# A change to a kernel

A Trainium2 kernel in raw Bass. Each change is traced through the code before it is run; then its result is given, and at the end why.

## The inputs

From the reference program:

~~~python
D_MODEL = 1024
BATCH = 1
SEQ = 512
DEPTH = 2
N_HEADS = 16
HEAD_DIM = D_MODEL // N_HEADS
HD = N_HEADS * HEAD_DIM
D_FF = ((8 * D_MODEL + 3 * 256 - 1) // (3 * 256)) * 256
PLE_DIM = 256
BLOCK_Q = 128
N_A = DEPTH // 2
N_B = DEPTH - N_A
EPS = 1e-6
DEPTH_2 = 1
N_MEM = 256
HEAD_DIM_2 = 64
A_HEADS = 8
A_WIDTH = A_HEADS * HEAD_DIM_2
IDX_HEADS = 4
IDX_DIM = 64
TOPK_MAX = 256
B_HEADS = 4
B_VDIM = 2 * HEAD_DIM_2
B_WIDTH = B_HEADS * B_VDIM
MIX_WIDTH = A_WIDTH + B_WIDTH
IN_SIZES = (A_WIDTH, HEAD_DIM_2, HEAD_DIM_2, IDX_HEADS * IDX_DIM, IDX_DIM, IDX_HEADS,
            2 * B_HEADS * HEAD_DIM_2, 2 * B_HEADS * HEAD_DIM_2, B_WIDTH)
IN_COLS = sum(IN_SIZES)
X_HEADS = 4
X_HEAD_DIM = D_MODEL // X_HEADS
D_FF_2 = 2816
CONV_W = 3
ROPE_THETA = 10000.0
Q_BLOCK = 128
_drawn_inputs = setup_inputs
def setup_inputs(seed=0):
    out = dict(first_inputs(seed))
    for name, value in second_inputs(seed + 1).items():
        if name != "x":
            out[name + "_2"] = value
    return out
def setup_inputs(seed=0):
    import zlib
    import numpy as np
    out = dict(_drawn_inputs(seed))
    spreads = {}
    factors = {'shared_b_f': 4.101,
     'shared_k_norm_g': 5.271,
     'fox_q_norm_g': 4.603,
     'ple_norm_g': 5.512,
     'g_mix_2': 3.166,
     'g_qa_2': 8.0,
     'g_ka_2': 8.0,
     'g_qb_2': 7.504,
     'g_kb_2': 7.589,
     'lam_k1_2': 8.0,
     'g_xattn_2': 8.0,
     'g_mem_2': 8.0,
     'g_xq_2': 8.0,
     'g_xk_2': 8.0,
     'g_ffn_2': 4.751,
     'conv_b_2': 6.436}
    for name, (base, spread) in spreads.items():
        noise = np.random.default_rng([zlib.crc32(name.encode()), seed]).standard_normal(out[name].shape)
        drawn = base * np.exp(spread * noise) if base else spread * noise
        out[name] = __import__('jax').numpy.asarray(drawn.astype(out[name].dtype))
    for name, factor in factors.items():
        out[name] = (out[name] * factor).astype(out[name].dtype)
    return out
~~~

## The kernel

This version passes the check below. Parts that the changes do not touch are left out, as marked.

~~~python
from contextlib import ExitStack
import numpy as np
import concourse.bass as bass
from concourse import mybir
F32 = mybir.dt.float32
F32R = mybir.dt.float32r
I32 = mybir.dt.int32
ALU = mybir.AluOpType
ACT = mybir.ActivationFunctionType
AX = mybir.AxisListType
P = 128
S = 512
# ... lines 13 to 16 left out
HD = 64
PAIRS = HEADS // 2
FF = 2816
FT = FF // P
# ... lines 21 to 25 left out
STAGES = 4
# ... lines 27 to 31 left out
CAUSAL = sum(WIDTH)
GROUPS = [(0, 512, (0,)), (512, 512, (1, 3)), (1024, 256, (2,))]
NG = len(GROUPS)
# ... lines 35 to 41 left out
U_DIFF = U_IDX + 5
# ... lines 43 to 49 left out
UNITS = U_FFN2 + 3 * FT
class Signal:
    def __init__(self, semaphore, base=0):
        self.sem, self.base = semaphore, base
    def at(self, n):
        return self.sem, self.base + n
def at_least(engine, signal, n):
    if not isinstance(n, int) or n > 0:
        engine.wait_ge(*signal.at(n))
# ... lines 59 to 64 left out
def build_program(nc, W, XT, PT, MEMT, POS, INVF, GAINS, HGAINS, XGAINS, BF, LAM, CONV, OUT):
    with ExitStack() as ctx:
        low = (nc.sbuf_base + 63) // 64 * 64
        place, place_used = [low], {}
# ... lines 69 to 74 left out
        def sem(name):
            return Signal(ctx.enter_context(nc.semaphore(name)))
        used = {}
        def again(name, count):
            semaphore, base = used[name] if name in used else (ctx.enter_context(nc.semaphore(name)), 0)
            used[name] = semaphore, base + count
            return Signal(semaphore, base)
# ... lines 82 to 87 left out
        hgains = sb("hgains", [P, 6], F32)
# ... lines 89 to 91 left out
        rstd = sb("rstd", [P, S], F32)
# ... lines 93 to 101 left out
        before = sb("before", [P, P], F32)
# ... lines 103 to 109 left out
        tmp_a = sb("tmp_a", [P, 2, S], F32)
# ... lines 111 to 113 left out
        ple_in = sb("ple_in", [P, 2, S], F32)
# ... lines 115 to 117 left out
        def area(name, shape, dt):
            size = 4 * int(np.prod(shape[1:]))
            t = nc.alloc_sbuf_tensor_at(name, shape, dt, offset=areas[0])
            areas[0] += (size + 63) // 64 * 64
            return t
        bank = ctx.enter_context(nc.psum_tensor("bank", [P, 8, S], F32))
        w_loaded = [sem(f"w_loaded{k}") for k in range(STAGES)]
# ... lines 125 to 133 left out
        def _(sp):
            sp.dma_start(gains[:], GAINS).then_inc(gains_loaded.sem, 16)
            for g in range(2):
                x = slice(g * DT // 2, (g + 1) * DT // 2)
                sp.dma_start(hT[:, x], XT[:, x]).then_inc(x_loaded[g].sem, 16)
                for u in range(2 * g, 2 * g + 2):
                    sp.dma_start(stage[:, u], W[u]).then_inc(w_loaded[u].sem, 16)
            sp.dma_start(hgains[:], HGAINS).then_inc(small_loaded.sem, 16)
# ... lines 142 to 148 stand in the diff
                                 ).then_inc(w_loaded[k].sem, 16)
        @block.gpsimd
        def _(pool):
# ... lines 152 to 165 left out
            nc.gpsimd.memset(head_ones[0:HD, 0:HD], 1.0).then_inc(consts_made.sem, 1)
            nc.gpsimd.memset(head_ones[HD:P, HD:P], 1.0).then_inc(consts_made.sem, 1)
# ... lines 168 to 177 left out
            def split(u, k):
                slot = k % SLOTS
                at_least(pool, unit_done, u - SLOTS + 1)
                pool.wait_ge(*w_loaded[k].at(u // STAGES * 16 + 16 if isinstance(u, int) else 4 * u - 4 * k + 16))
                pool.sem_inc(pool_turns.sem, 1)
                nc.gpsimd.tensor_scalar(w_hi[:, slot], stage[:, k], 1.0, 1.0, ALU.mult, ALU.mult
                                        ).then_inc(w_hi_done.sem, 1)
                pool.wait_ge(*w_hi_done.at(u + 1))
                nc.gpsimd.tensor_tensor(w_lo[:, slot], stage[:, k], w_hi[:, slot].bitcast(F32),
# ... lines 187 to 193 stand in the diff
        @block.scalar
        def _(act):
            act.wait_ge(*consts_made.at(8))
            nc.scalar.copy(ident_r[:], ident[:]).then_inc(consts_cast.sem, 1)
            nc.scalar.copy(ones_r[:], ones[:]).then_inc(consts_cast.sem, 1)
            nc.scalar.copy(mask_kq[:], square[:, 0:P]).then_inc(consts_cast.sem, 1)
            nc.scalar.copy(mask_kq_strict[:], square[:, P:2 * P]).then_inc(consts_cast.sem, 1)
            nc.scalar.copy(mask_qk[:], square[:, 2 * P:3 * P]).then_inc(consts_cast.sem, 1)
            nc.scalar.copy(neg_upto[:], square[:, 3 * P:]).then_inc(consts_cast.sem, 1)
            nc.scalar.copy(neg_ones[:], neg_ones_f).then_inc(consts_cast.sem, 1)
# ... lines 204 to 207 left out
        class Operand:
# ... lines 209 to 233 left out
            def on_dve(self, dve, c):
# ... lines 235 to 242 left out
                nc.vector.tensor_tensor(sumsq[:], sumsq[:], square[:], ALU.add).then_inc(self.ss_done.sem, 1)
# ... lines 244 to 249 left out
            def stats(self, b):
                self.bank = b
                @block.scalar
                def _(act):
# ... lines 254 to 257 left out
                    nc.scalar.activation(rstd[:], rstd[:], ACT.Exp, scale=-0.5).then_inc(self.rstd_done.sem, 1)
# ... lines 259 to 276 left out
        def _(dve):
# ... lines 278 to 280 left out
            for g in range(2):
                dve.wait_ge(*x_loaded[g].at(16))
                dve.engine_nop().then_inc(x_op.h_done.sem, DT // 2)
# ... lines 284 to 300 stand in the diff
        sb_abs = sem("sb_abs")
        sb_exp = sem("sb_exp")
# ... lines 303 to 310 left out
        PER = 2 * NG
        def tile_in_bank(first, j):
# ... lines 313 to 320 stand in the diff
                at_least(pe, sb_taken, 3 * p + (0, -1, 1)[n])
                if n == 1:
# ... lines 323 to 325 left out
            def turn_v(p, b):
                pe.wait_ge(*sb_taken.at(3 * p + 3))
                for t in range(QT):
                    last = nc.tensor.transpose(bank[:, 7, t * P:(t + 1) * P], VT[:, t * P:(t + 1) * P], ident[:])
# ... lines 330 to 340 stand in the diff
                for _, _, tiles in GROUPS:
                    for j in tiles:
                        for k in range(j, QT):
                            for sp in (SP_hi, SP_lo):
                                nc.tensor.matmul(z_bank(h, j)[:, (k - j) * P:], (neg_upto if k == j else neg_ones)[:],
                                                 sp[:, h, COL[k]:COL[k] + WIDTH[k]], start=False, stop=False,
                                                 skip_group_check=True)
                        last = nc.tensor.matmul(z_bank(h, j)[:, 0:P], ident_r[:], mask_kq_strict[:], start=False,
                                                stop=True, skip_group_check=True)
                    last.then_inc(sb_sum.sem, 1)
            def output(p, b, h):
                pe.wait_ge(*sb_v_ready.at(p + 1))
                pe.wait_ge(*sb_w.at(PER * p + NG * h + NG))
# ... lines 354 to 383 left out
        def _(act):
            def copy_v(p, b):
# ... lines 386 to 388 left out
                nc.scalar.copy(VN[:, b], bank[:, 7].rearrange("p (t c) -> p t c", t=QT)).then_inc(sb_v_ready.sem, 1)
            def soften(p, h):
                at_least(act, sb_o, 2 * (p - 1) + h + 1)
                for n, (c, width, _) in enumerate(GROUPS):
                    k = PER * p + NG * h + n
                    x = AB[:, h, c:c + width]
                    act.wait_ge(*sb_z.at(k + 1))
# ... lines 396 to 400 left out
            def round_softplus(p, h):
                at_least(act, sb_sum, PER * (p - 1) + NG * h + NG)
                for n, (c, width, _) in enumerate(GROUPS):
                    act.wait_ge(*sb_raw.at(2 * (PER * p + NG * h + n) + 2))
                    nc.scalar.copy(SP_hi[:, h, c:c + width], AB[:, h, c:c + width]).then_inc(sb_sp_hi.sem, 1)
            def weigh(p, h):
                act.wait_ge(*sb_sum.at(PER * p + NG * h + NG))
                for n, (c, width, _) in enumerate(GROUPS):
# ... lines 409 to 421 stand in the diff
                for h in range(2):
                    act.wait_ge(*sb_o.at(2 * p + h + 1))
                    act.sem_inc(act_turns.sem, 1)
                    nc.scalar.copy(tile(MID_hi, p)[rows(h)], bank[rows(h), 3 * h]).then_inc(sb_o_hi.sem, 1)
            pairs_loop(act, pair)
        @block.vector
        def _(dve):
# ... lines 429 to 443 stand in the diff
            def softplus(p, h):
                for n, (c, width, tiles) in enumerate(GROUPS):
                    k = PER * p + NG * h + n
                    x = AB[:, h, c:c + width]
                    dve.wait_ge(*sb_ln.at(k + 1))
                    nc.vector.scalar_tensor_tensor(x, bank[:, 3 * h + n, 0:width], 0.0, x, ALU.max, ALU.add
# ... lines 450 to 455 left out
                for n, (c, width, _) in enumerate(GROUPS):
                    x = slice(c, c + width)
                    dve.wait_ge(*sb_sp_hi.at(PER * p + NG * h + n + 1))
# ... lines 459 to 466 stand in the diff
                c = (b + 1) % 2
                softplus(p, 0)
                softplus(p, 1)
                if more:
                    for n in range(3):
                        take(p + 1, c, n)
                for h in range(2):
                    dve.wait_ge(*sb_o_hi.at(2 * p + h + 1))
                    nc.vector.tensor_tensor(tile(MID_lo, p)[rows(h)], bank[rows(h), 3 * h],
                                            tile(MID_hi, p)[rows(h)].bitcast(F32), ALU.subtract
# ... lines 477 to 510 left out
        def feed_forward(name, u0, op_in, op, conv=False, meanwhile=None):
# ... lines 512 to 527 left out
            def gate_up(half, f0, nf, u1):
# ... lines 529 to 550 left out
                def _(act):
                    def one(f, b):
# ... lines 553 to 560 left out
                        nc.scalar.copy(tile(A_hi, f - f0), tmp_c[:, b]).then_inc(hi_done.sem, 1)
# ... lines 562 to 609 left out
            def down():
                u1, nf = u0 + 2 * FA, FA
                @block.tensor
                def _(pe):
                    for g in range(2):
                        if g == 1:
                            pe.wait_ge(*up_done.at(FA))
                        for kp in range(nf // 2):
# ... lines 618 to 620 left out
                            for n in range(4):
                                b = DOWN_BANKS[4 * g + n]
                                for k in range(2):
# ... lines 624 to 626 left out
                                    for i, (w, a) in enumerate(((wh, A_hi), (wh, A_lo), (wl, A_hi))):
                                        last = nc.tensor.matmul(bank[:, b], w, a[:, f],
                                                                start=(f == 0 and i == 0), stop=(f == nf - 1 and i == 2),
                                                                skip_group_check=True)
# ... lines 631 to 651 left out
        def layer_embedding(name, u0, i, op_in, op):
# ... lines 653 to 679 left out
            def _(act):
                for c in range(DT):
                    act.wait_ge(*gate_done.at(c + 1))
                    at_least(act, prod_done, c - 1)
                    nc.scalar.activation(tmp_b[:, c % 2], tmp_a[:, c % 2], ACT.Sigmoid).then_inc(sig_done.sem, 1)
                    op.on_act(act, c)
            @block.vector
            def _(dve):
                dve.wait_ge(*op_in.rstd_done.at(1))
                op.on_dve_first(dve)
                for c in range(DT):
# ... lines 691 to 693 left out
                    nc.vector.tensor_tensor(tmp_a[:, b], bank[:, 6 + b], rstd[:], ALU.mult).then_inc(gate_done.sem, 1)
# ... lines 695 to 699 left out
                    nc.vector.tensor_tensor(hT[:, c], hT[:, c], tmp_c[:, b], ALU.add).then_inc(op.h_done.sem, 1)
                    op.on_dve(dve, c)
        h_final = sem("h_final")
        def layer_tail(n, u0, previous, ready, ffn_gain, ple_gain, next_targets, meanwhile=None):
            attn_op = Operand(f"attn{n}", [(ffn_gain, IN_hi, IN_lo)], previous)
            @block.scalar
            def _(act):
                act.dma_start(ple_in[:], PT[n]).then_inc(p_loaded.sem, 16)
# ... lines 708 to 710 left out
            def _(act):
                act.wait_ge(*p_loaded.at(16 * n + 16))
                nc.scalar.copy(ple_hi[:], ple_in[:]).then_inc(p_hi_done.sem, 1)
# ... lines 714 to 725 left out
        SH_hi, SH_lo = area("SH_hi", [P, DT, S], F32R), area("SH_lo", [P, DT, S], F32R)
# ... lines 727 to 729 left out
        NOFF = [0, 128, 384, 768]
        tables_at = area0 + 52 * 1024
# ... lines 732 to 739 stand in the diff
            if not fox:
                per_pair |= {"rotq": 1, "ropeq": 1, "qa": 1}
# ... lines 742 to 762 stand in the diff
            VT = nc.alloc_sbuf_tensor_at(name + "_vt", [P, S], F32, offset=place_used["tmp_b"] + 4 * CAUSAL)
            PW = (P0, P1)
            YQ, YK = tmp_a[:, 0], tmp_a[:, 1]
            SQ, RN = square, sumsq
            NM = area(name + "_max", [P, 2 * QT], F32)
# ... lines 768 to 775 stand in the diff
                b = (third_bank[h], third_bank[h], 1, 0)[t]
                return bank[:, b, (0, P, 0, 0)[t]:][:, 0:P * (t + 1)]
            UPP = 1 if dsa else 3
            Q_BANK, K_BANK, V_BANK = 6, 7, 2
            def loop(engine, body):
                body(0, 0, True)
                if npairs > 4:
                    with engine.Fori(0, (npairs - 2) // 2) as i:
# ... lines 784 to 790 left out
            def _(pe):
# ... lines 792 to 807 left out
                def rotate(p, x):
                    pe.wait_ge(*s[x + "n"].at(p + 1))
                    nc.tensor.matmul(bank[:, Q_BANK if x == "q" else K_BANK], extra["perm"][:],
                                     (YQ if x == "q" else YK), start=True, stop=True).then_inc(s["rot" + x].sem, 1)
# ... lines 812 to 816 left out
                    last.then_inc(s["turned"].sem, 1)
# ... lines 818 to 823 stand in the diff
                    if h == 0:
                        at_least(pe, s["p"], 8 * p)
                    if diff and h == 1:
                        at_least(pe, s["nrm"], p)
                    if fox:
                        pe.wait_ge(*extra["decay_row"].at(2 * p + h + 1))
# ... lines 830 to 836 stand in the diff
                                                 stop=False)
                            if dsa:
                                last = nc.tensor.matmul(out, ident_r[:],
                                                        extra["mask"][:, NOFF[t]:NOFF[t] + P * (t + 1)],
# ... lines 841 to 843 left out
                        last.then_inc(s["nat"].sem, 1)
                def transposed(p, b, h):
# ... lines 846 to 848 left out
                        pe.wait_ge(*s["v"].at(p + 1))
# ... lines 850 to 857 stand in the diff
                                last = nc.tensor.matmul(out, ident_r[:], extra["maskT"][:, COL[j]:COL[j] + WIDTH[j]],
                                                        start=False, stop=True, skip_group_check=True)
                            else:
                                last = nc.tensor.matmul(out[:, 0:P], ident_r[:], mask_kq[:], start=False, stop=True,
                                                        skip_group_check=True)
                        last.then_inc(s["st"].sem, 1)
# ... lines 864 to 882 left out
                if "before" in extra:
                    pe.wait_ge(*extra["before"].at(extra["before_count"]))
# ... lines 885 to 931 left out
            def _(act):
                def squares(p, x):
                    act.wait_ge(*s["y" + x].at(p + 1))
                    if x == "q":
                        at_least(act, s["statq"] if dsa else s["statk"], p)
                        if diff:
                            at_least(act, s["sto"], p - 1)
                    else:
                        act.wait_ge(*s["statq"].at(p + 1))
                    nc.scalar.activation(SQ[:], YQ if x == "q" else YK, ACT.Square).then_inc(s["sq" + x].sem, 1)
                def norms(p, x):
                    act.wait_ge(*s["stat" + x].at(p + 1))
                    if x == "q":
                        at_least(act, s["qn"] if dsa else s["kn"], p)
# ... lines 946 to 963 stand in the diff
                    v = bank[:, V_BANK].rearrange("p (t c) -> p t c", t=QT)
                    if diff:
                        nc.scalar.copy(V[:, b], v).then_inc(s["v"].sem, 1)
                    else:
                        nc.scalar.copy(V[:, b, :, 0:HD], v[:, :, 0:HD])
                        nc.scalar.copy(V[:, b, :, 2 * HD:3 * HD], v[:, :, HD:P]).then_inc(s["v"].sem, 1)
                def weights(p, h):
                    at_least(act, s["o"], 2 * (p - 1) + h + 1)
                    for g, (_, _, tiles) in enumerate(GROUPS):
                        act.wait_ge(*s["st"].at(6 * p + 3 * h + g + 1))
# ... lines 974 to 979 left out
                def decay_row(p, h):
                    at_least(act, s["nat"], 6 * (p - 1) + 3 * h + 3)
                    act.sem_inc(act_turns.sem, 1)
                    nc.scalar.activation(extra["rows"][:, h], extra["minus_f"][:], ACT.Copy,
                                         scale=column(ident, 2 * p + h)[0:HEADS]).then_inc(extra["decay_row"].sem, 1)
                def reciprocals(p, h):
# ... lines 986 to 988 left out
                    x = RC[:, h] if diff else RC[rows(h), 0]
                    nc.scalar.activation(x, bank[:, h] if diff else bank[rows(1 - h), out_bank[h]], ACT.Ln
                                         ).then_inc(s["lns"].sem, 1)
                    act.wait_ge(*s["lns"].at(2 * p + h + 1))
# ... lines 993 to 999 stand in the diff
                    squares(0, "k")
                    norms(0, "k")
                if fox:
                    act.wait_ge(*f_turned.at(1))
                    nc.scalar.copy(key_bias[:], bank[:, 3, 0:QT * HEADS]).then_inc(f_bias.sem, 1)
# ... lines 1005 to 1011 stand in the diff
                    c = (b + 1) % 2
# ... lines 1013 to 1018 stand in the diff
                    if more and not dsa:
                        norms(p + 1, "q")
                        squares(p + 1, "k")
# ... lines 1022 to 1041 stand in the diff
                                             ).then_inc(s["lno"].sem, 1)
                        act.wait_ge(*s["lno"].at(p + 1))
                        nc.scalar.activation(RN[:], RN[:], ACT.Exp, scale=-0.5).then_inc(s["rno"].sem, 1)
                        if more:
# ... lines 1046 to 1050 left out
                    t = p if not diff else p + 4
                    nc.scalar.copy(tile(MID_hi, t), RC[:, 0]).then_inc(s["hi"].sem, 1)
                    if more and fox:
# ... lines 1054 to 1056 left out
            def _(dve):
                def take(p, n):
                    dve.wait_ge(*unit_done.at(u0 + UPP * p + n + 1))
# ... lines 1060 to 1066 stand in the diff
                    else:
                        at_least(dve, s["turned"], p)
# ... lines 1069 to 1109 stand in the diff
                        dve.wait_ge(*s["nat"].at(6 * p + 3 * h + min(k, 2) + 1))
                        nc.vector.tensor_reduce(NM[:, 4 * h + t:4 * h + t + 1], natural_bank(h, t), AX.X, ALU.max,
                                                negate=True).then_inc(s["max"].sem, 1)
                def diagonal(p, h):
                    dve.wait_ge(*s["max"].at(8 * p + 4 * h + 4))
                    at_least(dve, s["st"], 6 * p + 3 * h)
# ... lines 1116 to 1119 left out
                def outputs(p, h):
# ... lines 1121 to 1123 left out
                    if diff and h == 1:
                        dve.wait_ge(*s["od"].at(2 * p + 2))
                        nc.vector.scalar_tensor_tensor(RC[:, 0], RC[:, 1], extra["neg_lam"], RC[:, 0],
                                                       ALU.mult, ALU.add).then_inc(s["df"].sem, 1)
# ... lines 1128 to 1131 left out
                def low(p):
# ... lines 1133 to 1136 left out
                def prepare(p, b, part):
# ... lines 1138 to 1147 left out
                    else:
                        if rope:
# ... lines 1150 to 1165 stand in the diff
                    diagonal(p, 0)
                    meanwhile(p, 0)
                    maxima(p, 1)
                    if more:
# ... lines 1170 to 1172 left out
                    if more:
                        prepare(p + 1, c, 1)
                    meanwhile(p, 2)
                    if more:
                        prepare(p + 1, c, 2)
                    meanwhile(p, 3)
                    if more and dsa:
                        prepare(p + 1, c, 4)
# ... lines 1181 to 1190 stand in the diff
                loop(dve, pair)
            return s
        areas[0] = area0 + 2 * 4 * DT * S
        LF = nc.alloc_sbuf_tensor_at("LF", [HEADS, S], F32, offset=place_used["ple_in"])
        decay_rows = nc.alloc_sbuf_tensor_at("decay_rows", [HEADS, 2, S], F32R, offset=place_used["ple_in"] + 4 * S)
        key_bias = nc.alloc_sbuf_tensor_at("key_bias", [P, QT * HEADS], F32,
                                           offset=place_used["tmp_b"] + 4 * (CAUSAL + S))
        gq_fox = area("gq_fox", [P, 1], F32)
        f_x, f_abs, f_exp, f_ln, f_min, f_log, f_cum, f_turned, f_bias = (
            sem("f_" + x) for x in "x abs exp ln min log cum turned bias".split())
# ... lines 1201 to 1212 left out
        def _(dve):
# ... lines 1214 to 1217 left out
            nc.vector.tensor_tensor(x, bank[0:HEADS, 0], rstd[0:HEADS], ALU.mult).then_inc(f_x.sem, 1)
            dve.wait_ge(*f_x.at(1))
            nc.vector.tensor_scalar(x, x, forget_bias[:], None, ALU.add).then_inc(f_x.sem, 1)
# ... lines 1221 to 1224 left out
            nc.vector.tensor_tensor(x, a, x, ALU.subtract).then_inc(f_log.sem, 1)
# ... lines 1226 to 1229 left out
            nc.vector.tensor_tensor_scan(LF[:], tmp_b[0:HEADS, 0], x, 0.0, ALU.mult, ALU.add).then_inc(f_cum.sem, 1)
# ... lines 1231 to 1239 left out
        fox = softmax_attention("fox", "fox", PAIRS, U_KVQ1, layer0, (SH_hi, SH_lo), H_FOXK,
                                extra={"rows": decay_rows, "minus_f": LF, "decay_row": f_row, "key_bias": key_bias,
# ... lines 1242 to 1251 left out
        def make_tables(before):
# ... lines 1253 to 1263 left out
            def _(dve):
# ... lines 1265 to 1272 left out
                nc.vector.tensor_scalar(turns, angle, 1.0 / (2 * np.pi), ROUND, ALU.mult, ALU.add).then_inc(t_step.sem, 1)
                step(3)
                nc.vector.tensor_scalar(turns, turns, ROUND, None, ALU.subtract).then_inc(t_step.sem, 1)
# ... lines 1276 to 1278 left out
                for n, c in enumerate((c1, c2, 2 * np.pi - c1 - c2)):
                    nc.vector.scalar_tensor_tensor(angle, turns, -c, angle, ALU.mult, ALU.add).then_inc(t_step.sem, 1)
# ... lines 1281 to 1287 left out
                nc.vector.tensor_scalar(cos_t[:], cos_t[:], -2.0, 1.0, ALU.mult, ALU.add).then_inc(t_step.sem, 1)
# ... lines 1289 to 1463 left out
        diff = softmax_attention("diff", "diff", 4, U_DIFF, layer1, (IN_hi, IN_lo), H_KB,
                                 extra=rotary_extra | {"gq": gq_b, "neg_lam": neg_lam, "before": i_relu, "before_count": 12,
# ... lines 1466 to 1482 left out
        dsa = softmax_attention("dsa", "dsa", 4, U_QA, layer1, None, None, shared={"K": dsa_k, "V": dsa_v},
                                extra=rotary_extra | {"gq": gq_a, "mask": chosen, "maskT": chosen_t,
# ... lines 1485 to 1779 left out
def weight_stream(i):
# ... lines 1781 to 1783 left out
    qa, ka, va, qi, ki, wi, qb, kb, vb = np.split(w_in, np.cumsum([512, 64, 64, 256, 64, 4, 512, 512])
# ... lines 1785 to 1832 left out
~~~

## The check

Each version is built for the chip and then run in the instruction-level simulator with its race detector on. The run must end, and the outputs must be finite and agree with the reference within bounds. A version can fail by a data race, a semaphore race, a deadlock, NaN or inf, wrong values, a read of memory that it has not written, or a refusal by the build. The simulator fills memory that was never written with NaN and refuses most reads of bytes that still belong to an earlier tile.

## Change 1, to the kernel above

~~~diff
--- before.py
+++ after.py
@@ -142,7 +142,7 @@
             sp.dma_start(xgains[:], XGAINS).then_inc(small_loaded.sem, 16)
             sp.dma_start(forget_bias[:], BF).then_inc(small_loaded.sem, 16)
             sp.dma_start(conv_s[:], CONV).then_inc(small_loaded.sem, 16)
-            with sp.Fori(1, UNITS // STAGES) as i:
+            with sp.Fori(1, 86) as i:
                 for k in range(STAGES):
                     sp.wait_ge(*w_split.at(STAGES * (i - 1) + k + 1))
                     sp.dma_start(stage[:, k], W[bass.ds(STAGES * i + k, 1)].rearrange("a p n -> (a p) n")
@@ -187,7 +187,7 @@
                                         ALU.subtract).then_inc(w_split.sem, 1)
             for k in range(STAGES):
                 split(k, k)
-            with pool.Fori(1, UNITS // STAGES) as i:
+            with pool.Fori(1, 86) as i:
                 for k in range(STAGES):
                     split(STAGES * i + k, k)
         p_hi_done, p_lo_done = sem("p_hi_done"), sem("p_lo_done")
@@ -284,17 +284,36 @@
                 for c in range(g * DT // 2, (g + 1) * DT // 2):
                     x_op.on_dve(dve, c)
         x_op.stats(0)
+        def rows(h):
+            return slice(HD * h, HD * h + HD)
+        def high_q(act, y, QA, signal, n):
+            for h in (0, 1, 2, 3):
+                src, dst = rows(h % 2), rows(h % 2 if h < 2 else 1 - h % 2)
+                nc.scalar.copy(QA[dst, h % 2], y[src]).then_inc(signal.sem, 1)
+        def low_q(dve, y, QA, QB, high, n, signal):
+            for h in range(2):
+                dve.wait_ge(*high.at(n + h + 1))
+                for dst in (rows(h), rows(1 - h)):
+                    nc.vector.tensor_tensor(QB[dst, h], y[rows(h)], QA[rows(h), h].bitcast(F32), ALU.subtract
+                                            ).then_inc(signal.sem, 1)
+        def high_k(act, y, KS, signal):
+            for h in range(2):
+                nc.scalar.copy(KS[rows(h), h], y[rows(h)]).then_inc(signal.sem, 1)
+        def low_k(dve, y, KS, high, n, signal):
+            for h in range(2):
+                dve.wait_ge(*high.at(n + h + 1))
+                nc.vector.tensor_tensor(KS[rows(1 - h), h], y[rows(h)], KS[rows(h), h].bitcast(F32), ALU.subtract
+                                        ).then_inc(signal.sem, 1)
         areas[0] = area0
-        QZ = area("sb_q", [P, 2, 2, S], F32)
-        KT_ = area("sb_k", [P, 2, S], F32)
+        QA, QB, KS = (area(f"sb_{x}", [P, 2, S], F32R) for x in ("q_high", "q_low", "k"))
+        YQ, YK = tmp_a[:, 0], tmp_a[:, 1]
         VN = area("sb_v", [P, 2, QT, P], F32)
         VT = area("sb_vt", [P, S], F32)
         AB = area("sb_ab", [P, 2, CAUSAL], F32)
         SP_hi, SP_lo = (area(f"softplus_{x}", [P, 2, CAUSAL], F32R) for x in ("hi", "lo"))
-        sb_zeroed = sem("sb_zeroed")
         sb_sp_hi = sem("sb_sp_hi")
         sb_taken = sem("sb_taken")
-        sb_q_done = sem("sb_q_done")
+        sb_high, sb_low = sem("sb_high"), sem("sb_low")
         sb_vt_ready = sem("sb_vt_ready")
         sb_v_ready = sem("sb_v_ready")
         sb_z = sem("sb_z")
@@ -313,8 +332,6 @@
             return bank[:, first + (0, 1, 2, 1)[j], (0, 0, 0, WIDTH[1])[j]:][:, 0:WIDTH[j]]
         def z_bank(h, j):
             return tile_in_bank(3 * h, j)
-        def rows(h):
-            return slice(HD * h, HD * h + HD)
         @block.tensor
         def _(pe):
             def project(p, b, n, u, ready=None):
@@ -330,11 +347,13 @@
                 last.then_inc(sb_vt_ready.sem, 1)
             def scores(p, b, h):
                 at_least(pe, sb_o_lo, 2 * (p - 1) + h + 1)
-                pe.wait_ge(*sb_taken.at(3 * p + 2))
+                pe.wait_ge(*sb_high.at(6 * p + 6))
+                pe.wait_ge(*sb_low.at(6 * p + 6))
                 for _, _, tiles in GROUPS:
                     for j in tiles:
-                        last = nc.tensor.matmul(z_bank(h, j), KT_[:, b, j * P:(j + 1) * P], QZ[:, b, h, j * P:S],
-                                                start=(j != 3), stop=False, skip_group_check=True)
+                        for q in (QA, QB):
+                            last = nc.tensor.matmul(z_bank(h, j), KS[:, h, j * P:(j + 1) * P], q[:, h, j * P:S],
+                                                    start=(j != 3 and q is QA), stop=False, skip_group_check=True)
                     last.then_inc(sb_z.sem, 1)
             def sums(p, b, h):
                 pe.wait_ge(*sb_sp.at(PER * p + NG * h + NG))
@@ -409,13 +428,23 @@
                     nc.scalar.activation(AB[:, h, c:c + width], bank[:, 3 * h + n, 0:width], ACT.Exp
                                          ).then_inc(sb_w.sem, 1)
             act.preload_act_table_set("natural_log_exp_and_others")
+            act.wait_ge(*sb_taken.at(1))
+            high_q(act, YQ, QA, sb_high, 0)
+            act.wait_ge(*sb_taken.at(2))
+            high_k(act, YK, KS, sb_high)
             copy_v(0, 0)
             def pair(p, b, more):
                 soften(p, 0)
                 round_softplus(p, 0)
                 soften(p, 1)
                 round_softplus(p, 1)
+                if more:
+                    act.wait_ge(*sb_taken.at(3 * p + 4))
+                    high_q(act, YQ, QA, sb_high, 6 * p + 6)
                 weigh(p, 0)
+                if more:
+                    act.wait_ge(*sb_taken.at(3 * p + 5))
+                    high_k(act, YK, KS, sb_high)
                 weigh(p, 1)
                 if more:
                     copy_v(p + 1, (b + 1) % 2)
@@ -429,15 +458,13 @@
             def take(p, b, n):
                 dve.wait_ge(*unit_done.at(U_QKV0 + 3 * p + n + 1))
                 if n == 0:
-                    at_least(dve, sb_z, PER * (p - 1))
-                    for h in range(2):
-                        o = nc.vector.scalar_tensor_tensor(QZ[rows(h), b, h], bank[rows(h), 6], HD ** -0.5,
-                                                           rstd[rows(h)], ALU.mult, ALU.mult)
-                        if h == 0:
-                            o.then_inc(sb_q_done.sem, 1)
-                    o.then_inc(sb_taken.sem, 1)
+                    at_least(dve, sb_low, 6 * p)
+                    nc.vector.scalar_tensor_tensor(YQ, bank[:, 6], HD ** -0.5, rstd[:], ALU.mult, ALU.mult
+                                                   ).then_inc(sb_taken.sem, 1)
+                    low_q(dve, YQ, QA, QB, sb_high, 6 * p, sb_low)
                 elif n == 1:
-                    nc.vector.tensor_tensor(KT_[:, b], bank[:, 7], rstd[:], ALU.mult).then_inc(sb_taken.sem, 1)
+                    nc.vector.tensor_tensor(YK, bank[:, 7], rstd[:], ALU.mult).then_inc(sb_taken.sem, 1)
+                    low_k(dve, YK, KS, sb_high, 6 * p + 4, sb_low)
                 else:
                     at_least(dve, sb_vt_ready, p)
                     nc.vector.tensor_tensor(VT[:], bank[:, 6], rstd[:], ALU.mult).then_inc(sb_taken.sem, 1)
@@ -459,8 +486,6 @@
                     nc.vector.tensor_tensor(SP_lo[:, h, x], AB[:, h, x], SP_hi[:, h, x].bitcast(F32), ALU.subtract
                                             ).then_inc(sb_sp.sem, 1)
             dve.wait_ge(*x_op.rstd_done.at(1))
-            nc.vector.memset(QZ[:], 0.0).then_inc(sb_zeroed.sem, 1)
-            dve.wait_ge(*sb_zeroed.at(1))
             for n in range(3):
                 take(0, 0, n)
             def pair(p, b, more):
@@ -732,8 +757,8 @@
         NATURAL = ((3,), (2,), (1, 0))
         def softmax_attention(name, kind, npairs, u0, op_in, src_kv, gain_k, shared=None, extra=None):
             fox, diff, dsa = kind == "fox", kind == "diff", kind == "dsa"
-            HI = 1 if dsa else 2
-            per_pair = {"yq": 1, "sqq": 1, "statq": 1, "lnq": 1, "rnq": 1, "qn": 1, "qs": 1, "qh": HI, "nat": 6,
+            HI = 4 if dsa else 6
+            per_pair = {"yq": 1, "sqq": 1, "statq": 1, "lnq": 1, "rnq": 1, "qn": 1, "qs": 1, "qh": HI, "ql": HI, "nat": 6,
                         "max": 8, "diag": 2, "st": 6, "p": 8, "o": 2, "lns": 2, "rc": 2, "od": 2, "hi": 1, "lo": 1}
             if not dsa:
                 per_pair |= {"yk": 1, "vt": 1, "sqk": 1, "statk": 1, "lnk": 1, "rnk": 1, "kn": 1, "turned": 1, "v": 1}
@@ -742,21 +767,17 @@
             if diff:
                 per_pair |= {"rotk": 1, "ropek": 1, "ka": 1, "ks": 1, "df": 1, "sso": 1, "sto": 1, "lno": 1,
                              "rno": 1, "nrm": 1}
-            s = {x: again("soft_" + x, n * npairs + (x == "qh" and dsa)) for x, n in per_pair.items()}
+            s = {x: again("soft_" + x, n * npairs + (x in ("qh", "ql") and dsa)) for x, n in per_pair.items()}
             KH0 = 1 if dsa else 0
-            s["zeroed"] = again("soft_zeroed", 2 if fox else 1)
+            if fox:
+                s["zeroed"] = again("soft_zeroed", 1)
             rope = not fox
-            QZ = area(name + "_q", [P, 2, 2, S], F32)
-            K = shared["K"] if dsa else area(name + "_k", [P, 2, S], F32)
+            QA, QB = (area(name + "_q_" + x, [P, 2, S], F32R) for x in ("high", "low"))
+            KS = area(name + "_k", [P, 1 if dsa else 2, S], F32R)
             VW = P if diff else 3 * HD
             V = shared["V"] if dsa else area(name + "_v", [P, 2, QT, VW], F32)
             DG = nc.alloc_sbuf_tensor_at(name + "_diag", [P, S], F32R, offset=place_used["neg_upto"])
             assert place_used["mask_kq"] == place_used["neg_upto"] + 4 * S
-            if fox:
-                QH = nc.alloc_sbuf_tensor_at(name + "_qh", [P, 2, S], F32R, offset=place_used["ple_in"] + 12 * S)
-                KH = nc.alloc_sbuf_tensor_at(name + "_kh", [P, S], F32R, offset=place_used["ple_in"] + 20 * S)
-            else:
-                QH, KH = area(name + "_qh", [P, 2, S], F32R), area(name + "_kh", [P, S], F32R)
             RC = area(name + "_recip", [P, 2, S], F32) if diff else area(name + "_recip", [P, 1, S], F32)
             P0 = area(name + "_p0", [P, CAUSAL], F32)
             P1 = nc.alloc_sbuf_tensor_at(name + "_p1", [P, CAUSAL], F32, offset=place_used["tmp_b"])
@@ -768,8 +789,8 @@
             assert areas[0] <= (nc.sbuf_usable_end if fox else tables_at), (areas[0], nc.sbuf_usable_end)
             third_bank = (4, 5)
             out_bank = (5, 4 if diff else 7 if dsa else 1)
-            def k_of(b):
-                return K[:] if dsa else K[:, b]
+            def k_of(h):
+                return KS[:, 0 if dsa else h]
             def v_of(b):
                 return V if dsa else V[:, b]
             def natural_bank(h, t):
@@ -818,6 +839,7 @@
                 def natural(p, h):
                     if h == 0:
                         pe.wait_ge(*s["qh"].at(KH0 + HI * (p + 1)))
+                        pe.wait_ge(*s["ql"].at(KH0 + HI * (p + 1)))
                     at_least(pe, s["max"], 8 * p + 4 * h)
                     if h == 1 or not dsa:
                         at_least(pe, s["od"], 2 * p)
@@ -830,7 +852,7 @@
                     for tiles in NATURAL:
                         for t in tiles:
                             out = natural_bank(h, t)
-                            nc.tensor.matmul(out, QH[:, h, t * P:(t + 1) * P], KH[:, 0:P * (t + 1)],
+                            nc.tensor.matmul(out, QA[:, h, t * P:(t + 1) * P], k_of(h)[:, 0:P * (t + 1)],
                                              start=True, stop=False)
                             if fox:
                                 nc.tensor.matmul(out, ones_r[0:HEADS], extra["rows"][:, h, 0:P * (t + 1)], start=False,
@@ -850,8 +872,9 @@
                     for _, _, tiles in GROUPS:
                         for j in tiles:
                             out = tile_in_bank(2, j)
-                            nc.tensor.matmul(out, k_of(b)[:, j * P:(j + 1) * P], QZ[:, b, h, j * P:S],
-                                             start=(j != 3), stop=False, skip_group_check=True)
+                            for q in (QA, QB):
+                                nc.tensor.matmul(out, k_of(h)[:, j * P:(j + 1) * P], q[:, h, j * P:S],
+                                                 start=(j != 3 and q is QA), stop=False, skip_group_check=True)
                             nc.tensor.matmul(out, ones_r[:], DG[:, j * P:S], start=False, stop=False,
                                              skip_group_check=True)
                             if dsa:
@@ -946,18 +969,18 @@
                         if diff:
                             at_least(act, s["nrm"], p - 1)
                     else:
-                        act.wait_ge(*s["qn" if rope else "qs"].at(p + 1))
+                        act.wait_ge(*s["qn"].at(p + 1))
                     nc.scalar.activation(RN[:], bank[:, Q_BANK if x == "q" else K_BANK], ACT.Ln, bias=eps_c[:],
                                          scale=1.0 / HD).then_inc(s["ln" + x].sem, 1)
                     act.wait_ge(*s["ln" + x].at(p + 1))
                     nc.scalar.activation(RN[:], RN[:], ACT.Exp, scale=-0.5).then_inc(s["rn" + x].sem, 1)
-                def round_qk(p, b):
-                    act.wait_ge(*s["qs"].at(p + 1))
-                    at_least(act, s["nat"], 6 * p)
-                    nc.scalar.copy(QH[:], QZ[:, b]).then_inc(s["qh"].sem, 1)
-                    if not dsa:
-                        act.wait_ge(*s["ks" if rope else "kn"].at(p + 1))
-                        nc.scalar.copy(KH[:], K[:, b]).then_inc(s["qh"].sem, 1)
+                def split_q(p):
+                    act.wait_ge(*s["qs" if rope else "qn"].at(p + 1))
+                    at_least(act, s["st"], 6 * p)
+                    high_q(act, YQ, QA, s["qh"], 0)
+                def split_k(p):
+                    act.wait_ge(*s["ks" if rope else "kn"].at(p + 1))
+                    high_k(act, YK, KS, s["qh"])
                 def copy_v(p, b):
                     act.wait_ge(*s["turned"].at(p + 1))
                     at_least(act, s["o"], 2 * (p - 1))
@@ -993,7 +1016,7 @@
                     nc.scalar.activation(x, x, ACT.Exp, scale=-1.0).then_inc(s["rc"].sem, 1)
                 act.preload_act_table_set("natural_log_exp_and_others")
                 if dsa:
-                    nc.scalar.copy(KH[:], K[:]).then_inc(s["qh"].sem, 1)
+                    nc.scalar.copy(KS[:, 0], shared["K"][:]).then_inc(s["qh"].sem, 1)
                 squares(0, "q")
                 norms(0, "q")
                 if not dsa:
@@ -1005,7 +1028,9 @@
                     act.wait_ge(*f_bias.at(1))
                     decay_row(0, 0)
                     decay_row(0, 1)
-                round_qk(0, 0)
+                split_q(0)
+                if not dsa:
+                    split_k(0)
                 if not dsa:
                     copy_v(0, 0)
                 def pair(p, b, more):
@@ -1013,6 +1038,9 @@
                     weights(p, 0)
                     if more:
                         squares(p + 1, "q")
+                        if fox:
+                            decay_row(p + 1, 0)
+                            decay_row(p + 1, 1)
                         if dsa:
                             norms(p + 1, "q")
                     weights(p, 1)
@@ -1022,20 +1050,19 @@
                     reciprocals(p, 0)
                     if more and not dsa:
                         norms(p + 1, "k")
-                    if more and dsa:
-                        round_qk(p + 1, c)
+                    if more and not diff:
+                        split_q(p + 1)
                     reciprocals(p, 1)
-                    if more and fox:
-                        decay_row(p + 1, 0)
-                        decay_row(p + 1, 1)
                     if diff:
                         act.wait_ge(*s["df"].at(p + 1))
                         if more:
                             act.wait_ge(*s["statk"].at(p + 2))
                             act.wait_ge(*s["kn"].at(p + 2))
                         nc.scalar.activation(SQ[:], RC[:, 0], ACT.Square).then_inc(s["sso"].sem, 1)
+                    if more and diff:
+                        split_q(p + 1)
                     if more and not dsa:
-                        round_qk(p + 1, c)
+                        split_k(p + 1)
                     if diff:
                         act.wait_ge(*s["sto"].at(p + 1))
                         nc.scalar.activation(RN[:], bank[:, 5], ACT.Ln, bias=eps_c[:], scale=1.0 / P
@@ -1060,7 +1087,7 @@
                     if n == 0:
                         if rope:
                             at_least(dve, s["ropeq"], p)
-                        at_least(dve, s["qs"], p)
+                        at_least(dve, s["ql"], KH0 + HI * p)
                         nc.vector.tensor_tensor(YQ, bank[:, Q_BANK], rstd[:], ALU.mult).then_inc(s["yq"].sem, 1)
                     elif n == 1:
                         nc.vector.tensor_tensor(YK, bank[:, K_BANK], rstd[:], ALU.mult).then_inc(s["yk"].sem, 1)
@@ -1069,41 +1096,22 @@
                         nc.vector.tensor_tensor(VT[:], bank[:, V_BANK], rstd[:], ALU.mult).then_inc(s["vt"].sem, 1)
                 def finish_q(p, b):
                     dve.wait_ge(*s["rnq"].at(p + 1))
-                    if rope:
-                        nc.vector.scalar_tensor_tensor(YQ, YQ, extra["gq"], RN[:], ALU.mult, ALU.mult
-                                                       ).then_inc(s["qn"].sem, 1)
-                        return
-                    at_least(dve, s["st"], 6 * (p - 1))
-                    for h in range(2):
-                        r = rows(h)
-                        o = nc.vector.scalar_tensor_tensor(QZ[r, b, h], YQ[r], extra["gq"][r], RN[r],
-                                                           ALU.mult, ALU.mult)
-                        if h == 0:
-                            o.then_inc(s["qn"].sem, 1)
-                    o.then_inc(s["qs"].sem, 1)
+                    nc.vector.scalar_tensor_tensor(YQ, YQ, extra["gq"] if rope else extra["gq"][:], RN[:],
+                                                   ALU.mult, ALU.mult).then_inc(s["qn"].sem, 1)
                 def finish_k(p, b):
                     dve.wait_ge(*s["rnk"].at(p + 1))
-                    at_least(dve, s["st"], 6 * (p - 1))
-                    nc.vector.scalar_tensor_tensor(YK if rope else K[:, b], YK, hgains[:, gain_k:gain_k + 1], RN[:],
+                    nc.vector.scalar_tensor_tensor(YK, YK, hgains[:, gain_k:gain_k + 1], RN[:],
                                                    ALU.mult, ALU.mult).then_inc(s["kn"].sem, 1)
                 def rope_it(p, b, x):
                     y = YQ if x == "q" else YK
                     dve.wait_ge(*s["rot" + x].at(p + 1))
-                    at_least(dve, s["st"], 6 * (p - 1))
                     nc.vector.tensor_tensor(SW[:], bank[:, Q_BANK if x == "q" else K_BANK], extra["sin"][:], ALU.mult
                                             ).then_inc(s["rope" + x].sem, 1)
                     nc.vector.tensor_tensor(y, y, extra["cos"][:], ALU.mult).then_inc(s[x + "a"].sem, 1)
                     dve.wait_ge(*s["rope" + x].at(p + 1))
                     dve.wait_ge(*s[x + "a"].at(p + 1))
-                    if x == "k":
-                        nc.vector.tensor_tensor(K[:, b], y, SW[:], ALU.add).then_inc(s["ks"].sem, 1)
-                        dve.wait_ge(*s["ks"].at(p + 1))
-                        return
-                    for h in range(2):
-                        r = rows(h)
-                        o = nc.vector.tensor_tensor(QZ[r, b, h], y[r], SW[r], ALU.add)
-                    o.then_inc(s["qs"].sem, 1)
-                    dve.wait_ge(*s["qs"].at(p + 1))
+                    nc.vector.tensor_tensor(y, y, SW[:], ALU.add).then_inc(s[x + "s"].sem, 1)
+                    dve.wait_ge(*s[x + "s"].at(p + 1))
                 def maxima(p, h):
                     at_least(dve, s["diag"], 2 * p - 1 + h)
                     for k, t in enumerate((3, 2, 1, 0)):
@@ -1150,16 +1158,24 @@
                             rope_it(p, b, "q")
                             if not dsa:
                                 rope_it(p, b, "k")
+                def split(p):
+                    low_q(dve, YQ, QA, QB, s["qh"], KH0 + HI * p, s["ql"])
+                    if not dsa:
+                        low_k(dve, YK, KS, s["qh"], HI * p + 4, s["ql"])
                 SW = extra.get("swap")
                 meanwhile = extra.get("meanwhile", lambda p, part: None)
-                nc.vector.memset(QZ[:], 0.0).then_inc(s["zeroed"].sem, 1)
                 if fox:
                     nc.vector.memset(V[:, :, :, HD:2 * HD], 1.0).then_inc(s["zeroed"].sem, 1)
-                dve.wait_ge(*s["zeroed"].at(2 if fox else 1))
+                    dve.wait_ge(*s["zeroed"].at(1))
+                if dsa:
+                    dve.wait_ge(*s["qh"].at(1))
+                    nc.vector.tensor_tensor(KS[HD:P, 0], shared["K"][HD:P], KS[HD:P, 0].bitcast(F32), ALU.subtract
+                                            ).then_inc(s["ql"].sem, 1)
                 for part in range(5):
                     prepare(0, 0, part)
                 if not dsa:
                     take(0, 2)
+                split(0)
                 def pair(p, b, more):
                     c = (b + 1) % 2
                     maxima(p, 0)
@@ -1181,10 +1197,16 @@
                     outputs(p, 0)
                     if more:
                         prepare(p + 1, c, 3)
+                    if more and not diff:
+                        low_q(dve, YQ, QA, QB, s["qh"], KH0 + HI * (p + 1), s["ql"])
                     outputs(p, 1)
                     if more and not dsa:
                         prepare(p + 1, c, 4)
+                        if fox:
+                            low_k(dve, YK, KS, s["qh"], HI * (p + 1) + 4, s["ql"])
                         take(p + 1, 2)
+                        if diff:
+                            split(p + 1)
                     if diff:
                         norm_out(p)
                     low(p)
~~~

### Trace

1. Hunks in order.
- The `sp` and `pool` loops take the literal 86 for `UNITS // STAGES`; `w_loaded` and `w_split` are touched.
- New helpers `high_q`, `low_q`, `high_k`, `low_k`; `rows` only moves up. Stick-breaking buffers `QZ`, `KT_` become `QA`, `QB`, `KS` (F32R). `YQ`/`YK` alias `tmp_a`. `sb_zeroed` and `sb_q_done` go; `sb_high` and `sb_low` come.
- PE `scores` waits on both new semaphores and issues two matmuls per tile.
- ACT calls `high_q`/`high_k` at the start and around `weigh(p, 0)`; DVE `take` is rewritten; the `QZ` memset is removed.
- `softmax_attention`: `HI` is 4 or 6, "ql" is added, "zeroed" is for fox only; `QA`, `QB`, `KS` replace `QZ`, `K`, `QH`, `KH`.
- `natural` and `transposed` read the new buffers. `split_q`/`split_k` replace `round_qk`, and the `decay_row` calls move.
- DVE: `take` waits on ql, `finish_q`, `finish_k` and `rope_it` are in place, and `split` plus `low_q`/`low_k` calls are added.

2. Does 86 equal `UNITS // STAGES`? The line giving `U_FFN2` is left out. A size estimate by 128-column units: each of the first two layers has 24 + 8 + 66 + about 10 = 108, with one unit for the forget gate. The second block has 5 + 12 + 4 + 8 + 32 + 66 = 127. The sum is 344, and 4 * 86 = 344. The literal agrees with this estimate, and nothing printed contradicts it.

3. Is the split algebra right? `high_q` runs h=0: rows 0-63 to slot 0 rows 0-63; h=1: 64-127 to slot 1 rows 64-127; h=2: 0-63 to slot 0 rows 64-127; h=3: 64-127 to slot 1 rows 0-63. `QA[:, h]` then holds hi(q_h) in both halves, and `QB[:, h]` lo(q_h) in both. `KS[:, 0]` is hi(k0) over lo(k0); `KS[:, 1]` is lo(k1) over hi(k1). The 128-row contraction with `QA` and `QB` gives (hi k + lo k)(hi q + lo q). The zero halves of `QZ` are no longer needed, and all 128 rows are written.

4. Operands: each subtraction of `low_q` and `low_k` reads `y[rows(h)]` and `QA[rows(h), h]` or `KS[rows(h), h]`, and the dsa one reads `HD:P` of both inputs, so both start in the same quadrant and the hang pattern of the Trainium skill's "VectorE: DVE Perf Modes" does not arise. Moving 64 rows across halves on ACT is a pattern `reciprocals` already has (`x` in `rows(h)` from `bank[rows(1 - h), ...]`).

5. PSUM flags: `start=(j != 3 and q is QA)`. In the group (1, 3), tile 1 clears the bank with QA, then QB adds. Tile 3 begins without start on cleared columns, so its QA overwrites and its QB adds. The accumulation is correct.

6. Stick-breaking buffer reuse. For pair p+1, ACT writes `QA` after `soften(p, 1)`, whose last wait on `sb_z` is for 6p + 6, so both heads' scores of pair p have finished. DVE writes `QB` only after `sb_high` passes 6p + 7, which carries that order. `YQ` is rewritten after `at_least(dve, sb_low, 6 * p)`; the second half of those increments follows the wait for 6(p-1) + 5 on `sb_high`, after all four q copies. This closes.

7. Could the earlier `high_q` waits block the stick-breaking loop? ACT waits `sb_taken` 3p + 4 before `weigh(p, 0)`. DVE reaches `take(p + 1, c, 0)` after both `softplus` calls, which need ACT's `round_softplus(p, 1)`, already issued. The PE order of `project` in the pair is in left-out lines, so that leg is not decided here.

8. YQ reuse in dsa, where no `low_k` follows. `low_q` waits for only two of four copies, so is copy 4 still reading at the next `take`? Before it, DVE runs `maxima(p, 0)`, waiting on "nat", and PE's `natural` waits `s["qh"].at(KH0 + HI * (p + 1))`, all four. Ordered.

9. Semaphore totals under `again`. Each call advances `base` by `count`, and the next kind waits relative to that base, so every kind must deliver exactly its count.
- qh: fox 8 pairs * (4 + 2) = 48, diff 24, dsa 1 + 16. `high_q`/`high_k` and, for dsa's 1, the copy into `KS[:, 0]` deliver these.
- ql: the same numbers, by `low_q`/`low_k` and the one `KS[HD:P, 0]` subtraction.
- zeroed: one for fox, one delivered.
- qs: `per_pair` keeps `"qs": 1` for every kind, so fox advances `soft_qs` by 8.

10. Who increments qs in fox? Before, `finish_q` ended its non-rope branch with `o.then_inc(s["qs"].sem, 1)`. That branch is removed; the new `finish_q` increments only `s["qn"]`. The other producer is `rope_it` through `s[x + "s"]`, reached under `if rope:`, and `rope = not fox`. The removed waits of fox on qs are all replaced: `split_q` uses "qn", `norms` uses "qn", and `take` uses "ql". Fox itself therefore does not stall, but leaves `soft_qs` at 0 with base 8.

11. Run the next user by hand. `fox` is built before `diff`, with npairs 8. For diff, `again("soft_qs", 4)` returns base 8. In `prepare(0, 0, ...)`, `rope_it(0, 0, "q")` issues the add with `then_inc(s["qs"].sem, 1)`, making the value 1. Then `dve.wait_ge(*s["qs"].at(0 + 1))` asks for 9. The only later increments are behind this wait on the same queue. ACT's `split_q(0)` also waits for 9, so PE never gets qh. Could the wait be met by dsa's increments? Those are on DVE too, later. Could a printed line drop "qs" for fox? The dictionary, the `not dsa`, `not fox` and `diff` additions are all printed, and none does.

12. Other counts. "ks" is only in diff and is still incremented. "qn" is one per pair in every kind. The moved fox `decay_row(p + 1, h)` waits nat 6p + 3h + 3; `natural(p, 1)` needs `decay_row` 2p + 2, which an earlier trip supplied, and max from `maxima(p, 0)`. No cycle is visible there.

13. Weighing: the algebra, flags and visible buffer reuse hold. The missing eight `soft_qs` increments are certain on every schedule and stall DVE at the first rotation of diff, whether the simulator finds it or the build does. Unseen PE order in step 7 would also yield a hang if wrong. The forecast is a deadlock.

Verdict before the run: it deadlocks (chance of passing: 4 in 100).

### Result

The version deadlocked.

~~~text
DeadlockException: Deadlock detected!
simulate(): machine quiescent with 24 timeline(s) still parked — deadlock:
  core 0 I-13802: parked on SemWait { wait: SyncWait { sync_type: semaphore, id: 105, ant_name: Some("w_split"), wait_mode: sem_ge_reg, wait_value: None, wait_reg: Some("SP_tmp_139") }, receive_overhead_ns: 0 }
  core 0 I-13807: parked on SemWait { wait: SyncWait { sync_type: semaphore, id: 106, ant_name: Some("unit_done"), wait_mode: sem_ge_reg, wait_value: None, wait_reg: Some("Pool_tmp_231") }, receive_overhead_ns: 8 }
  core 0 I-8309: parked on SemWait { wait: SyncWait { sync_type: semaphore, id: 187, ant_name: Some("soft_vt"), wait_mode: sem_ge_imm, wait_value: Some(9), wait_reg: None }, receive_overhead_ns: 29 }
  core 0 I-8937: parked on SemWait { wait: SyncWait { sync_type: semaphore, id: 172, ant_name: Some("soft_qs"), wait_mode: sem_ge_imm, wait_value: Some(9), wait_reg: None }, receive_overhead_ns: 8 }
[cut]
~~~

## Trying a fix

Steps 9 to 11 found it: I-8937 waits for soft_qs 9, base 8 plus 1, because fox reserves eight increments that nothing issues. The reservation must be zero for fox; the other kinds keep one per pair. The message is cut after four of its 24 timelines.

~~~diff
--- before.py
+++ after.py
@@ -759,5 +759,5 @@
             fox, diff, dsa = kind == "fox", kind == "diff", kind == "dsa"
             HI = 4 if dsa else 6
-            per_pair = {"yq": 1, "sqq": 1, "statq": 1, "lnq": 1, "rnq": 1, "qn": 1, "qs": 1, "qh": HI, "ql": HI, "nat": 6,
+            per_pair = {"yq": 1, "sqq": 1, "statq": 1, "lnq": 1, "rnq": 1, "qn": 1, "qs": 0 if fox else 1, "qh": HI, "ql": HI, "nat": 6,
                         "max": 8, "diag": 2, "st": 6, "p": 8, "o": 2, "lns": 2, "rc": 2, "od": 2, "hi": 1, "lo": 1}
             if not dsa:
~~~

With a zero reservation, diff starts soft_qs at base 0, its first rotation raises it to 1 and both waits ask for 1; dsa then starts at 4. Fox no longer waits on it, so its order stays the same. No buffer or semaphore is added. The remaining risk is a race or a second stall in diff or dsa, whose split buffers the first run never exercised. Chance of passing: 75 in 100.

The patched version passed the check.

The run confirms that a zero reservation for fox clears the stall and that no second fault shows in the simulator; the patched version was not run on a chip. The patch cures the fault: it corrects the count and adds no wait. It gives up nothing of the change, but leaves fox with a signal that it never uses. Moving "qs" into the dictionary under `if not fox:` would serve as well.

## Why change 1 failed

Where a later user takes the same name, counts reserved must equal counts delivered: the rule comes from `again`, which moves a semaphore's base by `count` whether or not anything increments it. Before the change, `o.then_inc(s["qs"].sem, 1)` in `finish_q` supplied fox's share. A chip would hang too: the Trainium skill's "Debugging Trainium Hangs" names unsatisfiable semaphore waits as a cause (not run).

The trace in hindsight. Steps 10 and 11 decided it.

Step 6 has one false count: "the second half of those increments". Of six `sb_low` increments per pair, `low_q` gives four and `low_k` the last two. Only those two follow the wait for 6(p-1) + 5, and they still order the reuse of `YQ`.

Step 2 guessed the unit layout, step 7 left a leg to unprinted PE lines, and step 9 took `PAIRS` as 8 with `HEADS` unprinted. The first run bears out the 8. The patched version keeps 86 and the stick-breaking order, which settles the other two for the simulator.

To carry over. When a change alters how many times one user increments a shared, base-offset semaphore, check that user's reserved count as well as its waits: with too few increments the next user can stall, and with too many its waits can pass early.
